# Gated linear attention, dilated window attention and two squared-ReLU MLPs

A Trainium2 kernel in Tile, and a series of changes to it. Each change is traced through the code, then its result is given.

The kernel keeps the residual `xr` in SBUF, except while it is parked in `xsp` for part of `phase_c`, as eight 128-row blocks of 1056 columns and works through it in three column chunks. The activations that `mm3` multiplies are held as a high and a low float32r half in `opH` and `opL`, and `mm3` adds three products per block into a `pj` bank of PSUM, which `resid` or an `evac` function then empties. Norms and attention steps are Python generators: each `tick` advances the head of `self.queue` once (twice on every sixth tick while `self.every` is 6) and every generator in `self.lanes` once, so the order in which their instructions are traced follows from counting ticks. Semaphores are generated from the traced order of accesses to each tile. Pools are opened and closed with exit stacks, and a pool opened later takes the space of a closed one as the tiles there are released.

## The inputs

The reference program's inputs, by name, type and shape:

~~~text
x_prompt: float32 [1, 1024, 1024]
x_sample: float32 [8, 4, 1024]
state_hgrn: float32 [1, 8, 8, 128, 128]
cache_win1_kv: float32 [8, 128, 2, 2, 128]
cache_win2_kv: float32 [8, 512, 2, 2, 128]
cache_win3_kv: float32 [8, 2048, 2, 2, 128]
a_norm: float32 [1, 1024]
a_w_in: float32 [1, 1024, 4096]
a_lb_logits: float32 [1, 1024]
a_out_norm: float32 [1, 1024]
a_w_out: float32 [1, 1024, 1024]
kv_norm: float32 [1024]
w_kv: float32 [1024, 1536]
k_norm: float32 [3, 128]
b_norm: float32 [1, 1024]
b_w_q: float32 [1, 1024, 3072]
q_norm: float32 [1, 3, 128]
b_w_o: float32 [1, 1024, 1024]
mlp_norm: float32 [2, 1024]
mlp_w_up: float32 [2, 1024, 4096]
mlp_w_down: float32 [2, 4096, 1024]
~~~

## The kernel

This version passes the check below. Parts that the changes do not touch are left out, as marked.

~~~python
from collections import deque
from contextlib import ExitStack
import numpy as np
import concourse.bacc as bacc
import concourse.bass as bass
import concourse.tile as tile
from concourse import mybir
from concourse.bass_utils import run_bass_kernel_spmd
F32 = mybir.dt.float32
F32R = mybir.dt.float32r
U8 = mybir.dt.uint8
AF = mybir.ActivationFunctionType
ALU = mybir.AluOpType
AX = mybir.AxisListType
PSUM = bass.MemoryType.PSUM
P = 128
KD = 8
NT = 1056
NP_ = 1024
NS = 32
CW = 352
NCH = 3
CHUNKS = tuple(slice(i * CW, (i + 1) * CW) for i in range(NCH))
MLPCH = (slice(0, 384), slice(384, 768), slice(768, 1056))
PW = 384
NEED = (8, 16, 24)
EPS = 1e-6
LEVELS = (64, 32, 16, 8, 4, 2, 1)
GS = 4
DIL = (1, 4, 16)
SCALE = 128.0 ** -0.5
NEG = -1e30
WAIT = 3
SWAP = [(i + 16) % 32 for i in range(32)]
G_A, G_AO, G_M0, G_M1, G_KV, G_B = range(6)
def view(t, off, *dims):
    return bass.AP(t.tensor, t.offset + off, [t.ap[0], *([s, n] for s, n in dims)])
class Kern:
    def __init__(self, nc, tc, aps, ctx):
        self.nc, self.tc, self.a, self.ctx = nc, tc, aps, ctx
        self.const = ctx.enter_context(tc.tile_pool(name="const", bufs=1))
        self.rs = ctx.enter_context(tc.tile_pool(name="rs", bufs=2))
        self.op = [self.const.tile([P, KD, NT], F32R, name=n) for n in ("opH", "opL")]
        self.chunks = CHUNKS
        self.wp = ctx.enter_context(tc.tile_pool(name="wp", bufs=2))
        self.pp = ctx.enter_context(tc.tile_pool(name="pp", bufs=4, space=PSUM))
        self.pg = ctx.enter_context(tc.tile_pool(name="pg", bufs=4, space=PSUM))
# ... lines 48 to 56 left out
    def bank(self):
        return self.pg.tile([P, 512], F32, name="g")
    def ld(self, pool, name, shape, dt=F32):
        t = pool.tile(shape, dt, name=name)
        self.nc.sync.dma_start(t, self.a[name])
        return t
    def consts0(self):
        nc, c = self.nc, self.const
        nc.scalar.preload_act_table_set("natural_log_exp_and_others")
        self.onesD = c.tile([P, P], F32, name="onesD")
        nc.vector.memset(self.onesD, 1.0 / 1024)
        self.onesH = c.tile([P, P], F32, name="onesH")
        nc.vector.memset(self.onesH, 1.0 / 128)
        self.eps = c.tile([P, 1], F32, name="eps")
        nc.vector.memset(self.eps, EPS)
        self.gains = self.ld(c, "gains", [P, 6, KD])
    def open_res(self):
        self.rctx = ExitStack()
        p = self.rctx.enter_context(self.tc.tile_pool(name=f"res{self.wi}", bufs=1, side="right", reuse_waits="tile"))
        self.xr = p.tile([P, KD, NT], F32, name="xr")
    def close_res(self):
        self.rctx.close()
# ... lines 79 to 89 left out
        def mlp(layer):
            up = lambda g, js: q.extend((a["w_up"][layer, g * GS + j], None, False) for j in js)
            up(0, range(GS))
            for g in range(ng - 1):
                up(g + 1, (0,))
                q.extend((a["w_dn"][layer, g, i], None, False, True) for i in range(GS))
                up(g + 1, range(1, GS))
            q.extend((a["w_dn"][layer, ng - 1, i], None, i in (1, 2)) for i in range(GS))
# ... lines 98 to 105 left out
    def _prep(self, i):
# ... lines 107 to 109 left out
        def pair(hi, lo, j, raw):
            nc.scalar.activation(hi[:, j:j + 4, :], raw, AF.Copy)
            nc.gpsimd.tensor_tensor(lo[:, j:j + 4, :], raw, hi[:, j:j + 4, :].bitcast(F32), op=ALU.subtract)
        with self.tc.high_priority(offset=400 if i > 1 else 0):
            if x == "q":
                hi, lo = (self.cp.tile([P, NP_], F32, name="q", bufs=6).bitcast(F32R).rearrange("p (k m) -> p k m", m=P)
                          for _ in range(2))
            else:
                hi = pool.tile([P, 8, P], F32R, name="whi" + s)
                lo = pool.tile([P, 8, P], F32R, name="wlo" + s)
            raws = []
            for j in (0, 4):
                raw = (self.wx if x is True and self.rawx else self.wp).tile([P, 4, P], F32, name="wraw")
# ... lines 123 to 128 left out
        if two:
            with self.tc.high_priority(offset=20):
                sh = self.wx.tile([P, 8, P], F32R, name="whix")
                sl = self.wx.tile([P, 8, P], F32R, name="wlox")
                (a11, a12), (a21, a22) = ((r[:, :2], r[:, 2:]) for r in raws)
                t, u = (self.wx.tile([P, 4, P], F32, name="wsum") for _ in range(2))
# ... lines 135 to 142 left out
    def wahead(self, i):
        if i < len(self.wq) and i not in self.wt and not (self.wq[i][2] == "q" and not self.merged or
                                                                (self.wq[i][2] in (True, "p") or self.wq[i][3:]) and self.wx is None):
            self._prep(i)
    def wnext(self):
        i = self.wi
        self.wi += 1
        self.wahead(i)
        self.wahead(i + 1)
        return self.wt.pop(i)
    def mm3(self, ps, w, x, ks):
        nc = self.nc
        (wh, wl), (xh, xl) = w, x
        for i, (kw, kx) in enumerate(ks):
            nc.tensor.matmul(ps, wh[:, kw, :], xh[:, kx, :], start=(i == 0), stop=False)
            nc.tensor.matmul(ps, wh[:, kw, :], xl[:, kx, :], start=False, stop=False)
            nc.tensor.matmul(ps, wl[:, kw, :], xh[:, kx, :], start=False, stop=(i == len(ks) - 1))
            if self.fine and 2 * i + 2 == len(ks):
                self.tick()
    K8 = [(k, k) for k in range(KD)]
    def proj(self, w, ops, evac):
        self.proj_n([w], ops, [evac])
    def proj_n(self, ws, ops, evacs):
        for c in range(NCH):
            for w, evac in zip(ws, evacs):
                ps = self.proj_bank(c)
                self.mm3(ps, w, ops[c], self.K8)
                evac(c, ps)
                self.tick()
    def proj_bank(self, c):
        sl = self.chunks[c]
        return self.pp.tile([P, 512], F32, name="pj")[:, :sl.stop - sl.start]
    def resid(self, m, c, ps):
        x = self.xr[:, m, self.chunks[c]]
        self.nc.vector.tensor_tensor(x, x, ps, op=ALU.add)
    def accum(self, items, ops, chunk_outer):
        todo = [(m, c) for c in range(NCH) for m in items] if chunk_outer else [(m, c) for m in items for c in range(NCH)]
        for (m, w, ks), c in todo:
            ps = self.proj_bank(c)
            self.mm3(ps, w, ops[c], ks)
            self.resid(m, c, ps)
            self.tick()
    def quarter_items(self, tiles, off):
        return [(2 * i + e, t, [(4 * e + k, off + k) for k in range(4)]) for i, t in enumerate(tiles) for e in range(2)]
    def new_ops(self, chunks):
        return [tuple(t[:, :, sl] for t in self.op) for sl in chunks]
    def split(self, c, k, ops, x, pool=False):
        nc = self.nc
        h, l = ops[c]
        nc.scalar.activation(h[:, k, :], x, AF.Copy)
        (nc.gpsimd if pool else nc.vector).tensor_tensor(l[:, k, :], x, h[:, k, :].bitcast(F32), op=ALU.subtract)
    def rstd_of(self, ms, n, rows=P):
        nc = self.nc
        r = self.rs.tile([P, 512], F32, name="rstd")[:rows, :n]
        nc.scalar.activation(r, ms, AF.Ln, bias=self.eps[:rows, 0:1])
        nc.scalar.activation(r, r, AF.Exp, scale=-0.5)
        return r
    def open_norm(self):
        self.nctx = ExitStack()
        p = self.nctx.enter_context(self.tc.tile_pool(name=f"nrm{self.wi}", bufs=6, reuse_waits="tile"))
        self.tmp = lambda n: p.tile([P, PW], F32, name="tmp")[:, :n]
        self.sq = self.tmp
        self.acc = lambda n: p.tile([P, PW], F32, name="sqacc", bufs=1)[:, :n]
    def norm(self, gi, ops, need, gaps=(3, 3, 2), hp=0):
        nc = self.nc
        steps = 0
        for c, sl in enumerate(self.chunks_of(ops)):
            n = sl.stop - sl.start
            ac = self.acc(n)
            for k in range(KD):
                while steps < need[c] - (KD - 1 - k):
                    yield
                    steps += 1
                with self.tc.high_priority(offset=hp):
                    if k == 0:
                        nc.scalar.activation(ac, self.xr[:, 0, sl], AF.Square)
                    else:
                        t = self.sq(n)
                        nc.scalar.activation(t, self.xr[:, k, sl], AF.Square)
                        nc.vector.tensor_tensor(ac, ac, t, op=ALU.add)
            for _ in range(gaps[c]):
                yield
                steps += 1
            with self.tc.high_priority(offset=hp):
                ps = self.bank()[:, :n]
                nc.tensor.matmul(ps, self.onesD, ac, start=True, stop=True)
                r = self.rstd_of(ps, n)
                for k in range(KD):
                    t = self.tmp(n)
                    xk = self.xr[:, k, sl]
                    if gi is None:
                        nc.vector.tensor_tensor(t, xk, r, op=ALU.mult)
                    else:
                        nc.vector.scalar_tensor_tensor(t, xk, self.gains[:, gi, k:k + 1], r, op0=ALU.mult, op1=ALU.mult)
                    self.split(c, k, ops, t, pool=(k % 3 != 0))
    def chunks_of(self, ops):
        return CHUNKS if ops[0][0].shape[-1] == CW else MLPCH
    def phase_a(self):
        nc, tc, a = self.nc, self.tc, self.a
        for c in range(NCH):
            for k in range(0, KD, 2):
                nc.sync.dma_start(self.xr[:, k:k + 2, c * CW:(c + 1) * CW], a["xP"][c, :, k:k + 2, :])
            self.wahead(c)
        c = self.const
        lbl = self.ld(c, "lb", [P, KD])
        self.ident = self.ld(c, "ident", [P, P])
        e = c.tile([P, 3, KD], F32, name="lbt")
        nc.vector.tensor_tensor(e[:, 0], lbl, lbl, op=ALU.subtract)
        nc.scalar.activation(e[:, 0], e[:, 0], AF.Exp)
        nc.vector.reciprocal(e[:, 1], e[:, 0])
        nc.vector.tensor_tensor(e[:, 0], e[:, 0], e[:, 1], op=ALU.mult)
        nc.vector.tensor_tensor(e[:, 1], e[:, 0], e[:, 0], op=ALU.subtract)
        nc.vector.tensor_scalar(e[:, 2], e[:, 1], -1.0, 1.0, op0=ALU.mult, op1=ALU.add)
        self.lb, self.omlb = e[:, 1], e[:, 2]
        ctx = ExitStack()
        s1 = ctx.enter_context(tc.tile_pool(name="gla1", bufs=1, reuse_waits="tile"))
        gp = self.gp = ctx.enter_context(tc.tile_pool(name="gla", bufs=2, reuse_waits="tile"))
        self.tmp = lambda n: gp.tile([P, 512], F32, name="lv", bufs=5)[:, :n]
        acc = gp.tile([P, NT], F32, name="og", bufs=1)
        accs = [acc[:, sl] for sl in CHUNKS]
        self.acc = lambda n: accs.pop()
        sqs = gp.tile([P, NT], F32, name="vT", bufs=1)
        sqs = [sqs[:, sl] for sl in CHUNKS] * KD
        self.sq = lambda n: sqs.pop()
        ops = self.new_ops(CHUNKS)
        norm = self.norm(G_A, ops, (0, 0, 0), (0, 1, 1), 150)
        next(norm)
        self.lanes.append(norm)
        self.mb = self.ld(s1, "mb", [P, 12])
        self.masks = s1.tile([P, 1920], U8, name="masks")
        self.A = s1.tile([P, 512], F32, name="A")
        nc.gpsimd.memset(self.A, 0.0)
        self.reset = self.ld(s1, "reset", [P, 480])
        self.so = s1.tile([P, 8, NS], F32, name="s_o")
        hp = lambda: tc.high_priority(offset=300)
        def ev_to(t):
            def ev(c, ps):
                with hp():
                    nc.scalar.activation(t[:, c * CW:(c + 1) * CW], ps, AF.Copy)
            return ev
        def sigmoid(x, mul):
            for c in range(NCH):
                x_ = x[:, c * CW:(c + 1) * CW]
                n = gp.tile([P, CW], F32, name="sg")
                nc.vector.scalar_tensor_tensor(n, x_, -1.0, x_, op0=ALU.mult, op1=ALU.min)
                nc.scalar.activation(n, n, AF.Exp)
                nc.scalar.activation(n, n, AF.Ln, bias=1.0)
                o = n if mul else x_
                nc.vector.scalar_tensor_tensor(o, x_, 0.0, n, op0=ALU.min, op1=ALU.subtract)
                nc.scalar.activation(o, o, AF.Exp)
                if mul:
                    nc.vector.tensor_tensor(x_, x_, n, op=ALU.mult)
        def ev_f(h, b, kt, lf):
            def ev(c, ps):
                sl = slice(c * CW, (c + 1) * CW)
                with hp():
                    f = gp.tile([P, CW], F32, name="fr")
                    nc.scalar.activation(f, ps, AF.Copy)
                n = gp.tile([P, CW], F32, name="fn", bufs=1)
# ... lines 302 to 322 left out
        def gate(h, og):
            self.proj(self.wnext(), ops, ev_to(og))
            sigmoid(og, False)
            nc.gpsimd.tensor_copy(self.so[:, h, :], og[:, NP_:])
        self.fine = True
        for h in range(8):
            b = gp.tile([P, NT], F32, name="b")
            kt = gp.tile([P, NT], F32, name="k")
            q = gp.tile([P, NT], F32, name="q")
            lf = gp.tile([P, NT], F32, name="lf", bufs=1)
            if h == 0:
                w = [self.wnext(), self.wnext()]
                self.proj_n(w, ops, [ev_f(h, b, kt, lf), ev_to(q)])
                for i in range(4):
                    mt = gp.tile([P, 512], F32, name="lv", bufs=5)[:, :480]
# ... lines 338 to 344 left out
            vT = gp.tile([P, NT], F32, name="vT", bufs=1)
            self.proj(self.wnext(), ops, ev_to(vT))
            if h % 4 == 0:
                new = [gp.tile([P, 4, NS], F32, name=f"s_{n}", bufs=1) for n in "bkqv"]
            for d, s in zip(new, (b, kt, q, vT)):
                nc.gpsimd.tensor_copy(d[:, h % 4, :], s[:, NP_:])
            og = gp.tile([P, NT], F32, name="og", bufs=1)
            self.queue.append(self.gla(h, b, kt, q, vT, og))
            if h == 3:
                self.lanes.append(self.gla_sample(0, new))
        gate(7, og)
        self.lanes.append(self.gla_sample(1, new))
        self.chunks = MLPCH
        ops = self.new_ops(MLPCH)
        def part(hs):
            for c, sl in enumerate(MLPCH):
                if c == 2:
                    for h in hs:
                        t = self.xr[:, h, NP_:]
                        nc.vector.tensor_tensor(t, t, self.so[:, h, :], op=ALU.mult)
                for k in hs:
                    self.split(c, k, ops, self.xr[:, k, sl])
                nc.sync.dma_start(self.xr[:, hs.start:hs.stop, sl], a["xT"][:, hs.start:hs.stop, sl])
        part(range(4))
        self.accum(self.quarter_items([self.wnext(), self.wnext()], 0), ops, False)
        self.drain()
        self.fine = False
        part(range(4, 8))
        ctx.close()
        self.open_norm()
        self.lanes.append(self.norm(G_M0, ops, NEED, (3, 3, 0), 100))
        ctx = ExitStack()
        self.wx = ctx.enter_context(tc.tile_pool(name="wxA", bufs=4, reuse_waits="tile"))
        self.rawx = True
        items = self.quarter_items([self.wnext(), self.wnext()], 4)
        items += [(4 + i, self.wnext(), self.K8) for i in range(4)]
        self.rawx = False
        self.accum(items, ops, True)
        ctx.close()
        self.wx = None
        return ops
    def gla_levels(self, b, kt, q, levels, A):
        nc = self.nc
        nc.gpsimd.memset(A, 0.0)
        for h in levels:
            lv_t = self.gp.tile([P, P], F32, name="slv", bufs=2)[:, :]
            r = lambda t: t.rearrange("p (n w) -> p n w", w=2 * h)
            lv, bv, kv, qv = r(lv_t), r(b), r(kt), r(q)
            nc.gpsimd.tensor_tensor(lv, bv, bv[:, :, h - 1:h].to_broadcast([P, 64 // h, 2 * h]), op=ALU.subtract)
            nc.scalar.activation(lv[:, :, h:], lv[:, :, h:], AF.Exp)
            nc.scalar.activation(lv[:, :, :h], lv[:, :, :h], AF.Exp, scale=-1.0)
            nc.vector.tensor_tensor(lv[:, :, h:], lv[:, :, h:], qv[:, :, h:], op=ALU.mult)
            nc.vector.tensor_tensor(lv[:, :, :h], lv[:, :, :h], kv[:, :, :h], op=ALU.mult)
            yield
            ps = self.bank()[:, :P]
            nc.tensor.matmul(ps, lv_t, lv_t, start=True, stop=True)
            m = self.masks[:, 256 * LEVELS.index(h):][:, :64]
            nc.vector.copy_predicated(r(A)[:, :, h:], m.rearrange("p (n w) -> p n w", w=h), r(ps)[:, :, h:])
        ps = self.bank()[:, :P]
        nc.tensor.matmul(ps, kt, q, start=True, stop=True)
        nc.vector.copy_predicated(A, self.masks[:, 1792:], ps)
    def transp(self, dst, src, n, w=P):
        nc = self.nc
        ps = self.bank()
        for c in range(n):
            nc.tensor.transpose(ps[:w, c * P:(c + 1) * P], src[:, c * w:(c + 1) * w], self.ident)
        nc.scalar.activation(dst, ps[:w, :n * P].rearrange("p (c t) -> p c t", t=P), AF.Copy)
    def decays(self, b, kt, q):
        nc, gp = self.nc, self.gp
        r = lambda x: x.rearrange("p (c t) -> p c t", t=4)
        kd = gp.tile([P, P], F32, name="slv", bufs=2)[:, :]
        nc.gpsimd.tensor_tensor(r(kd), r(b)[:, :, 3:4].to_broadcast([P, 32, 4]), r(b), op=ALU.subtract)
        nc.scalar.activation(kd, kd, AF.Exp)
        nc.vector.tensor_tensor(kd, kd, kt, op=ALU.mult)
        qe = gp.tile([P, P], F32, name="sqe", bufs=1)
        nc.scalar.activation(qe, b, AF.Exp)
        ebl = gp.tile([P, 32], F32, name="sebl", bufs=1)
        nc.gpsimd.tensor_copy(ebl, r(qe)[:, :, 3])
        nc.vector.tensor_tensor(qe, qe, q, op=ALU.mult)
        return kd, qe, ebl
    def level(self, h, b, kt, q):
        nc = self.nc
        lv = self.gp.tile([P, 512], F32, name="lv", bufs=5)[:, :]
# ... lines 428 to 434 left out
        km = self.gp.tile([P, 256], F32, name="lk", bufs=3)[:, :]
# ... lines 436 to 450 left out
    def chunk_decays(self, b, kt, q):
        nc, gp = self.nc, self.gp
        r = lambda t: t.rearrange("p (d n w) -> p d n w", d=2, w=P)
        kd = gp.tile([P, 512], F32, name="lv", bufs=5)[:, :]
# ... lines 455 to 457 left out
        qe = gp.tile([P, 512], F32, name="lv", bufs=5)[:, :]
        nc.scalar.activation(qe, b, AF.Exp)
        ebl = gp.tile([P, 4], F32, name="ebl")
# ... lines 461 to 463 left out
    def gla(self, h, b, kt, q, vT, og):
        nc, gp, a = self.nc, self.gp, self.a
        vt = gp.tile([P, 8, P], F32, name="vt8", bufs=1)
# ... lines 467 to 469 left out
        def ahead(n):
            for i in range(max(made, default=-1) + 1, min(n + 1, 16)):
                hs = slice(i // 8 * 512, i // 8 * 512 + 512)
                x = b[:, hs], kt[:, hs], q[:, hs]
                made[i] = self.level(LEVELS[i % 8], *x) if i % 8 < 7 else self.chunk_decays(*x)
        ahead(1)
        yield
        S = None
        for half in range(2):
            sl = slice(half * 512, half * 512 + 512)
            kh, qh = kt[:, sl], q[:, sl]
            A = self.A[:, :]
# ... lines 482 to 494 left out
            kdT = gp.tile([P, 4, P], F32, name="kdT", bufs=1)
# ... lines 496 to 502 left out
            for c in (0, 2, 1, 3):
                s = slice(c * P, (c + 1) * P)
                states.append((c, s, S))
                Sn = gp.tile([P, P], F32, name="S", bufs=5)
# ... lines 507 to 511 left out
                S = Sn
# ... lines 513 to 531 left out
    def squares(self, o, n, small=False):
        nc, gp = self.nc, self.gp
        osb, sq = (gp.tile([P, P], F32, name="slv", bufs=2) for _ in range(2)) if small else (
            gp.tile([P, 4, P], F32, name="kdT", bufs=1).rearrange("p c t -> p (c t)"),
            gp.tile([P, 512], F32, name="lv", bufs=5))
        with self.tc.high_priority(offset=100):
            nc.scalar.activation(sq, o[:, :n], AF.Square)
            nc.scalar.activation(osb, o[:, :n], AF.Copy)
        return osb, sq
    def head_rstd(self, sq, n):
        ms = self.bank()[:, :n]
        self.nc.tensor.matmul(ms, self.onesH, sq, start=True, stop=True)
        return self.rstd_of(ms, n)
    def gla_sample(self, g, new):
        nc, gp, a = self.nc, self.gp, self.a
        if g == 1:
            whole = []
            for j, (n, k) in enumerate((("b", 2), ("k", 2), ("q", 2), ("lf", 1))):
                t = gp.tile([P, NT], F32, name=n, bufs=k)
# ... lines 551 to 555 left out
        vt = gp.tile([P, 1, P], F32, name="svt", bufs=1)
        self.transp(vt, vT, 1)
        A = gp.tile([P, P], F32, name="sA", bufs=1)[:, :]
# ... lines 559 to 563 left out
        kdT = gp.tile([P, 1, P], F32, name="skd", bufs=1)
        self.transp(kdT, kd, 1)
        ot = gp.tile([P, P], F32, name="ot", bufs=1)
        yield
        for i in range(4):
            vm = gp.tile([P, 2, P], F32, name="vm", bufs=1)
# ... lines 570 to 572 left out
            for j in range(0, 4, 2):
                if g == 0:
                    st = [gp.tile([P, 2, P], F32, name="st", bufs=2) for _ in range(2)]
# ... lines 576 to 578 left out
                else:
                    st = [t[:, bs, :] for t in whole[j:j + 2]]
                ps = self.bank()
                for x in range(2):
                    r = slice(32 * (j + x), 32 * (j + x) + 32)
                    nc.tensor.matmul(ps[r, :256], qe[:, r], st[x].rearrange("p b v -> p (b v)"),
                                     start=True, stop=True, tile_position=(0, r.start))
                u = self.bank()
                for x in range(2):
                    km = gp.tile([P, P], F32, name="km")
                    nc.scalar.activation(km, kdT[:, 0, :], AF.Copy, scale=self.mb[:, 8 + j + x:9 + j + x])
                    nc.tensor.matmul(u[:, 256 * x:256 * x + 256], km, vm.rearrange("p b v -> p (b v)"), start=True, stop=True)
                    e = 8 * (j + x) + 2 * i
                    nc.gpsimd.tensor_tensor(st[x], st[x], ebl[:, e:e + 2][:, :, None].to_broadcast([P, 2, P]), op=ALU.mult)
                for x in range(2):
                    nc.vector.tensor_tensor(st[x], st[x], u[:, 256 * x:256 * x + 256].rearrange("p (b v) -> p b v", b=2), op=ALU.add)
                    if g == 0:
                        nc.sync.dma_start(a["st_s"][j + x, :, bs, :], st[x])
                r = slice(32 * j, 32 * j + 64)
                for k in range(2):
# ... lines 599 to 602 left out
                    else:
                        nc.vector.scalar_tensor_tensor(ot[r], pk, m, ot[r], op0=ALU.mult, op1=ALU.add)
                yield
        if g == 1:
            for j in range(4):
                nc.sync.dma_start(a["st_s"][4 + j], whole[j])
        o = self.bank()
        nc.tensor.matmul(o[:, :P], vt[:, 0, :], A, start=True, stop=False)
        nc.tensor.matmul(o[:, :P], ot, self.ident, start=False, stop=True)
        osb, sq = self.squares(o, P, True)
        yield
        r = self.head_rstd(sq, P)
        nc.vector.tensor_tensor(osb, osb, r, op=ALU.mult)
        nc.vector.tensor_tensor(self.xr[:, hs, NP_:], osb.rearrange("p (h t) -> p h t", t=NS),
                                self.gains[:, G_AO, hs][:, :, None].to_broadcast([P, 4, NS]), op=ALU.mult)
    def mlp(self, layer, ops, after=None):
        nc, tc = self.nc, self.tc
        NG = 32 // GS
        ctx = ExitStack()
        self.wx = ctx.enter_context(tc.tile_pool(name=f"wxm{layer}", bufs=2, reuse_waits="tile"))
        hpool = self.hp = ctx.enter_context(tc.tile_pool(name=f"mlp{layer}", bufs=2, reuse_waits="tile"))
        def split(dst, x, pool=False):
            hi, lo = dst
            nc.scalar.activation(hi, x, AF.Copy)
            (nc.gpsimd if pool else nc.vector).tensor_tensor(lo, x, hi.bitcast(F32), op=ALU.subtract)
        def ev_up(hs, hb, j, tmp, last):
            i, e = divmod(j, 2)
            def ev(c, ps):
                n = ps.shape[-1]
                with tc.high_priority(offset=200):
                    r = self.tmp(n)
                    nc.scalar.activation(r, ps, AF.Relu)
                nc.vector.tensor_tensor(r, r, r, op=ALU.mult)
                if c == 2:
                    return split(hs[2 * e + i], r, True)
                tmp[e, c] = r
                sub = lambda x, y: nc.vector.tensor_tensor(x, y, x, op=ALU.subtract)
                h = hb[i]
                if c == 0:
                    split(h[e], r, True)
                elif last:
                    split(h[2 + e], r)
# ... lines 645 to 648 left out
                else:
# ... lines 650 to 654 left out
                    split(h[4], t2)
                    nc.vector.tensor_tensor(t4, t4, t2, op=ALU.subtract)
                    split(h[6], t4)
            return ev
        def hidden(g):
            last = g == NG - 1
            early = (0, 2) if last else (0, 3)
            two = lambda shape, name, bufs: [hpool.tile(shape, F32R, name=name + x, bufs=bufs) for x in "HL"]
            cut = lambda t, k: tuple(x[:, k] for x in t)
            hs, hb = {}, ({}, {})
            a, b = two([P, 1, 288], "h0", 2), two([P, 2, PW], "hp", 2)
            hs[0] = cut(a, 0)
            for n, k in enumerate(early):
                hb[0][k] = cut(b, n)
            def rest():
                a, b, c = two([P, 3, 288], "h", 1), two([P, 5, PW], "hq", 1), two([P, 7, PW], "hb", 1)
                hs.update((k, cut(a, k - 1)) for k in range(1, 4))
                hb[0].update((k, cut(b, n)) for n, k in enumerate(k for k in range(7) if k not in early))
                hb[1].update((k, cut(c, k)) for k in range(7))
            return hs, hb, rest
        def ups(g, js):
            hs, hb, rest, evs = made[g]
            for j in js:
                if j == 1:
                    rest()
                self.proj(self.wnext(), ops, evs[j])
# ... lines 681 to 685 left out
                made[g] = hs, hb, rest, [ev_up(hs, hb, j, tmps[j // 2], g == NG - 1) for j in range(GS)]
                ups(g, (0,))
            if g:
                hs, hb = made.pop(g - 1)[:2]
                if g < NG:
                    for p in range(4):
                        self.down(2 * p, self.wnext(), hs, hb)
            if g < NG:
                ups(g, range(1, GS))
        w = [self.wnext() for _ in range(4)]
        if after:
            self.lanes.append(self.norm(None, after, NEED))
        for c in range(NCH):
            for m in range(8):
                at = lambda k: hs[k] if c == 2 else hb[k % 2][2 * c + k // 2]
                ps = self.proj_bank(c)
                self.mmx(ps, [(w[m // 2], 4 * (m % 2) + k, at(k)) for k in range(4)])
                self.resid(m, c, ps)
                self.tick()
        ctx.close()
        self.wx = None
    def mmx(self, ps, items, start=True, stop=True):
        nc = self.nc
        for i, ((wh, wl), kw, (xh, xl)) in enumerate(items):
            nc.tensor.matmul(ps, wh[:, kw, :], xh, start=start and i == 0, stop=False, skip_group_check=True)
            nc.tensor.matmul(ps, wh[:, kw, :], xl, start=False, stop=False, skip_group_check=True)
            nc.tensor.matmul(ps, wl[:, kw, :], xh, start=False, stop=stop and i == len(items) - 1, skip_group_check=True)
    def down(self, m, ws, hs, hb):
        w, s = ws
        x = lambda i, c: self.xr[:, m + i, self.chunks[c]]
        def prod(ps, w, kw, b, start=False, stop=False):
            self.mmx(ps, [(w, kw + i, hb[i][b]) for i in range(2)], start, stop)
        def add(i, c, ps):
            with self.tc.high_priority(offset=30):
                self.nc.vector.tensor_tensor(x(i, c), x(i, c), ps, op=ALU.add)
        def alone(i):
            ps = self.bank()[:, :288]
            self.mmx(ps, [(w, 4 * i + k, hs[k]) for k in range(4)])
            self.resid(m + i, 2, ps)
        A, B = (self.pp.tile([P, 512], F32, name="pj")[:, :PW] for _ in range(2))
        C = self.bank()[:, :PW]
        prod(A, w, 0, 0, True)
        add(0, 0, A)
        prod(C, w, 2, 1, True, True)
        prod(B, s, 4, 5, True)
        add(0, 0, C)
        add(1, 1, B)
        prod(A, s, 2, 4)
        add(1, 0, A)
        alone(0)
        prod(B, w, 6, 6, stop=True)
        add(1, 0, B)
        prod(A, s, 0, 3)
        add(1, 1, A)
        alone(1)
        prod(A, s, 6, 2, stop=True)
        add(0, 1, A)
    def tick(self):
        for _ in range(2 if self.every and self.ticks % self.every == 0 else 1):
            while self.queue and next(self.queue[0], "end") == "end":
                self.queue.popleft()
        self.ticks += 1
        for lane in list(self.lanes):
            if next(lane, "end") == "end":
                self.lanes.remove(lane)
    def drain(self):
        while self.queue or self.lanes:
            self.tick()
    def phase_c(self, ops):
        nc, tc, a = self.nc, self.tc, self.a
        self.drain()
        self.nctx.close()
        self.chunks = CHUNKS
        for c in range(NCH):
            sl = slice(c * CW, (c + 1) * CW)
            nc.sync.dma_start(a["xsp"][:, :, sl], self.xr[:, :, sl])
        self.close_res()
        cxa, cxb = ExitStack(), ExitStack()
        cp = self.cp = cxa.enter_context(tc.tile_pool(name="att", bufs=2, reuse_waits="tile"))
        cb = self.cb = cxb.enter_context(tc.tile_pool(name="prj", bufs=1, side="right", reuse_waits="tile"))
        self.cos = self.ld(cb, "cos", [32, NT])
        self.sin = self.ld(cb, "sin", [32, NT])
        one = lambda n, s: cp.tile(s, F32, name=n, bufs=1)
# ... lines 769 to 778 left out
        for u in units:
            self.queue.append(self.unit(*u, ops, u == units[0]))
            if u == (1, 0):
                self.lanes.append(self.merge(0, self.to_dram))
        att = self.queue.pop()
        self.drain()
        cxb.close()
        self.open_res()
        self.chunks = MLPCH
        ops = self.new_ops(MLPCH)
        for c, sl in enumerate(MLPCH):
            for i in range(2):
                t = cp.tile([P, 768], F32, name="mu", bufs=1)[:, :2 * (sl.stop - sl.start)].rearrange("p (h t) -> p h t", h=2)
                nc.sync.dma_start(t, a["oT"][:, 2 * i:2 * i + 2, sl])
                nc.scalar.activation(ops[c][0][:, 2 * i:2 * i + 2], t, AF.Copy)
                nc.vector.tensor_tensor(ops[c][1][:, 2 * i:2 * i + 2], t, ops[c][0][:, 2 * i:2 * i + 2].bitcast(F32), op=ALU.subtract)
            nc.sync.dma_start(self.xr[:, :, sl], a["xsp"][:, :, sl])
        def tail():
            yield from att
            yield from self.merge(1, self.to_ops)
        self.queue.append(tail())
        self.every, self.ticks = 6, 0
        self.half_o(ops, 0)
        self.every = 0
        self.acc = lambda n: cp.tile([P, 512], F32, name="us")[:, :n]
        self.sq = self.tmp = lambda n: cp.tile([P, 512], F32, name="pt", bufs=4)[:, :n]
        while not self.merged:
            self.tick()
        w = [self.wnext() for _ in range(4)]
        self.lanes.append(self.norm(G_M1, ops, NEED))
        for c, sl in enumerate(MLPCH):
            while self.merged < -(-min(sl.stop, NP_ + P) // P) * 2 - (c == 2):
                next(self.queue[0])
            for m, t, ks in self.quarter_items(w, 4):
                ps = self.proj_bank(c)
                self.mm3(ps, t, ops[c], ks)
                self.resid(m, c, ps)
                self.tick()
        self.drain()
        cxa.close()
        self.open_norm()
        return ops
    def half_o(self, ops, off):
        for i in range(4):
            w = self.wnext()
            self.accum([(2 * i + e, w, [(4 * e + k, off + k) for k in range(4)]) for e in range(2)], ops, i == 0)
    def nat(self, t, g, lo, hi):
        d = DIL[g]
        if d == 1:
            return t[:, lo:hi]
        return t.rearrange("p (a l) -> p l a", a=d)[:, lo // d:hi // d, :]
    def nat_in(self, t, g):
        d = DIL[g]
        return t if d == 1 else t.rearrange("p (l a) -> p l a", a=d)
# ... lines 833 to 848 left out
    def rot_on(self, x, f, cs, sn, n):
        nc = self.nc
        sw = self.cb.tile([32, 512], F32, name="rsw", bufs=2)[:, :n]
        nc.vector.stream_shuffle(sw, x, SWAP)
        nc.gpsimd.tensor_tensor(f(x), f(x), cs, op=ALU.mult)
        nc.vector.tensor_tensor(f(sw), f(sw), sn, op=ALU.mult)
        nc.vector.tensor_tensor(x, x, sw, op=ALU.add)
    def unit(self, kv, g, ops, first):
        nc, tc, cp, cb, a = self.nc, self.tc, self.cp, self.cb, self.a
        hp = lambda: tc.high_priority(offset=300)
        kt = cp.tile([P, NP_], F32, name="kt")
        vT = cb.tile([P, NP_], F32, name="vT")
        su = cp.tile([P, 5, NS], F32, name="su")
        sv = cp.tile([P, NS], F32, name="sv")
        def span(c):
            lo, hi = c * CW, min(NP_, (c + 1) * CW)
            return lo, hi, hi - lo
        def ev_k(c, ps):
            lo, hi, n = span(c)
            raw = ps
            sq = cb.tile([P, CW], F32, name="hsq")
# ... lines 870 to 878 left out
        def ev_v(c, ps):
            lo, hi, n = span(c)
            with hp():
                nc.scalar.activation(self.nat(vT, g, lo, hi), self.nat_in(ps[:, :n], g), AF.Copy)
                if n < CW:
                    nc.scalar.activation(sv, ps[:, n:], AF.Copy)
# ... lines 885 to 894 left out
        rq = cp.tile([P, 8, 4], F32, name="rq")
        qs = []
        def columns(p, R):
            yield from (None,) * 2
            ps = self.bank()
            for j in range(8):
                nc.tensor.transpose(ps[:, j * 64:(j + 1) * 64], R[:, j * P:(j + 1) * P], self.ident[:64, :64])
            nc.vector.tensor_scalar(rq[:, :, 2 * p:2 * p + 2], ps.rearrange("p (j r x) -> p j r x", r=2, x=32)[:, :, :, 0],
                                    SCALE, None, op0=ALU.mult)
        for p in range(2):
            sqs = [cb.tile([P, 2, CW], F32, name=f"sq{c}") for c in range(NCH)]
            for e in range(2):
                q = cp.tile([P, NP_], F32, name="q", bufs=6)
                def ev_q(c, ps):
                    lo, hi, n = span(c)
                    with hp():
                        nc.scalar.activation(self.nat(q, g, lo, hi), self.nat_in(ps[:, :n], g), AF.Copy, scale=gain)
                        nc.scalar.activation(sqs[c][:, e, :n], ps[:, :n], AF.Square)
                        if n < CW:
                            nc.scalar.activation(su[:, 1 + 2 * p + e, :], ps[:, n:], AF.Copy)
# ... lines 915 to 917 left out
            R = cb.tile([64, NP_], F32, name="R")
# ... lines 919 to 925 left out
            for c in range(NCH):
                lo, hi, n = span(c)
                rows = slice(64 * (c % 2), 64 * (c % 2) + 64)
                r = self.rs.tile([P, 512], F32, name="rstd")[rows, :n]
# ... lines 930 to 932 left out
        sq = cp.tile([P, 4 * NS], F32, name="ssq", bufs=1)
# ... lines 934 to 945 left out
    def attend(self, kv, g, qs, kt, vT, rq, su, sv):
        cp = self.cp
        vt = cp.tile([P, 8, P], F32, name="vt", bufs=1)
# ... lines 949 to 951 left out
        md = cp.tile([P, 8, 4, 2], F32, name="md")
# ... lines 953 to 965 left out
    def window(self, g, j):
        if g == 2:
            return [j], self.band3
        if (g == 0 and j == 0) or (g == 1 and j % 2 == 0):
            return [j], self.band[:, P:]
        return [j - 1, j], self.band
    def att1(self, g, j, qs, kt, rq, md):
# ... lines 973 to 976 left out
        pr = cp.tile([P, 4, 256], F32, name="pr", bufs=2)
        nm = cp.tile([P, 4], F32, name="nm", bufs=3)
# ... lines 979 to 991 left out
    def att2(self, g, j, pr):
        nc, cp = self.nc, self.cp
        pts = []
        for i in range(len(self.window(g, j)[0])):
            ps = self.bank()
            for r in range(4):
                nc.tensor.transpose(ps[:, r * P:(r + 1) * P], pr[:, r, i * P:(i + 1) * P], self.ident)
            pt = cp.tile([P, 512], F32, name="pt", bufs=4)
            nc.scalar.activation(pt, ps, AF.Copy)
            pts.append(pt)
        return pts
    def att3(self, kv, g, j, pts, vt):
# ... lines 1004 to 1010 left out
        us = cp.tile([P, 512], F32, name="us")
# ... lines 1012 to 1035 left out
    def samp(self, kv, g, su, sv):
# ... lines 1037 to 1042 left out
        load = lambda src: (lambda t: (nc.sync.dma_start(t, src), t)[1])(
            cp.tile([P, 2048], F32, name="cc", bufs=1)[:, :src.shape[1]])
        vs = cp.tile([NS, P], F32, name="vs")
# ... lines 1046 to 1061 left out
        S = cp.tile([P, 4, 256], F32, name="pr", bufs=2).rearrange("p a b -> p (a b)")
        m = cp.tile([P, 4], F32, name="sm")
# ... lines 1064 to 1074 left out
        pt, pn = (cp.tile([P, 512], F32, name="pt", bufs=4).rearrange("p (k x) -> p k x", x=P) for _ in range(2))
# ... lines 1076 to 1091 left out
    def coeffs(self, c, m, den, n):
        nc = self.nc
        M, D = c[:, 3, 0], c[:, 3, 1]
        nc.vector.tensor_tensor(M, m[:, 0], m[:, 1], op=ALU.max)
        nc.vector.tensor_tensor(M, M, m[:, 2], op=ALU.max)
        nc.vector.tensor_tensor(c[:, 0], m, M[:, None, :].to_broadcast([P, 3, n]), op=ALU.subtract)
        nc.scalar.activation(c[:, 0], c[:, 0], AF.Exp)
        nc.vector.tensor_tensor(c[:, 1], c[:, 0], den, op=ALU.mult)
        nc.vector.tensor_tensor(D, c[:, 1, 0], c[:, 1, 1], op=ALU.add)
        nc.vector.tensor_tensor(D, D, c[:, 1, 2], op=ALU.add)
        nc.vector.reciprocal(D, D)
        nc.vector.tensor_tensor(c[:, 2], c[:, 0], D[:, None, :].to_broadcast([P, 3, n]), op=ALU.mult)
    def merge(self, kv, put):
        nc, cp, a = self.nc, self.cp, self.a
        m = cp.tile([P, 3, 8, 8], F32, name="mmd", bufs=1)
# ... lines 1107 to 1109 left out
        c = cp.tile([P, 4, 3, 32], F32, name="mc", bufs=1)
        self.coeffs(c, mv[:, 0], mv[:, 1], 32)
        cf = c[:, 2].rearrange("p g (n r) -> p g n r", r=4)
        cs = cp.tile([P, 4, 3, 1], F32, name="mcs", bufs=1)
        us = self.uo[kv][:, :, None, :]
        self.coeffs(cs, us[:, :, :, P], us[:, :, :, P + 1], 1)
        def load(n, half):
            u = (cp.tile([P, 768], F32, name="mu", bufs=1) if kv == 0 else
                 cp.tile([P, NP_], F32, name="kt")[:, :768])
            nc.sync.dma_start(u.rearrange("p (g x) -> p g x", g=3),
                              a["ub"][kv, :, n * P:(n + 1) * P, 2 * half:2 * half + 2].rearrange("g t r d -> t g (r d)"))
            return u.rearrange("p (g r d) -> p g r d", g=3, r=2)
# ... lines 1122 to 1124 left out
        for i, (n, half) in enumerate(items + [(8, 0)]):
# ... lines 1126 to 1128 left out
            R = 2 if n < 8 else 1
            o = cp.tile([P, 2, P], F32, name="mo")
# ... lines 1131 to 1146 left out
    def to_dram(self, src, h, lo):
        _, k, n = src.shape
        t = self.cp.tile([P, 2, P], F32, name="om", bufs=1).rearrange("p a b -> p (a b)")[:, :k * n].rearrange("p (h t) -> p h t", h=k)
        self.nc.scalar.activation(t, src, AF.Copy)
        self.nc.sync.dma_start(self.a["oT"][:, h:h + k, lo:lo + n], t)
    def to_ops(self, src, h, lo):
        _, k, n = src.shape
        dH, dL = (t[:, 4 + h:4 + h + k, lo:lo + n] for t in self.op)
        self.nc.scalar.activation(dH, src, AF.Copy)
        self.nc.vector.tensor_tensor(dL, src, dH.bitcast(F32), op=ALU.subtract)
def trace(nc, tc, aps, stage=99):
    def dbg():
        k.drain()
        k.nctx.close()
        nc.sync.dma_start(aps["dbg"], k.xr)
        k.close_res()
# ... lines 1163 to 1188 left out
def pack_w(w):
    K, N = w.shape
    return np.ascontiguousarray(w.reshape(K // P, P, N // P, P).transpose(2, 1, 0, 3))
def pack_q(w):
    return np.ascontiguousarray(w.reshape(4, P, 4, 2, P).transpose(2, 1, 3, 0, 4).reshape(4, P, 8, P))
def pack_two(w):
    return np.ascontiguousarray(w.reshape(2, 2, P, 4, 2, P).transpose(3, 2, 4, 1, 0, 5).reshape(4, P, 8, P))
def pack_g(g):
    return np.ascontiguousarray(g.reshape(-1, P).T)
# ... lines 1198 to 1270 left out
OUTS = {"st_p": (8, P, P), "st_s": (8, P, 8, P), "k_p": (2, 3, P, NP_), "v_p": (2, 3, P, NP_),
# ... lines 1272 to 1285 left out
def kernel(**inputs):
    d = host_in({k: np.asarray(v) for k, v in inputs.items()})
    nc = bacc.Bacc("TRN2", target_bir_lowering=False, num_devices=1, dynamic_dma_scratch_size=1024)
    aps = {}
    for n, v in d.items():
        aps[n] = nc.dram_tensor(n, v.shape, mybir.dt.from_np(v.dtype), kind="ExternalInput").ap()
    for n, shape in OUTS.items():
        aps[n] = nc.dram_tensor(n, shape, F32, kind="ExternalOutput").ap()
    with tile.TileContext(nc) as tc:
        trace(nc, tc, aps)
    r = run_bass_kernel_spmd(nc, [d], core_ids=[0])
    return host_out(r.results[0])
~~~

## The check

Each version is built for the chip and then run in the instruction-level simulator with its race detector on. The run must end, and the outputs must be finite and agree with the reference within bounds. A version can fail by a data race (a PSUM bank conflict among them), a semaphore race, a deadlock, NaN or inf, wrong values, a read of memory that it has not written, or a refusal by the build. The simulator fills memory that was never written with NaN and refuses most reads of bytes that still belong to an earlier tile. Tile gives a tile its slot at its first write; tiles of one tag take their slots in the order in which the code first writes them, while other ready work may be reordered; a deadlock over slots is found when the kernel is built.

## Change 1, to the kernel above

~~~diff
--- before.py
+++ after.py
@@ -235,6 +235,40 @@
                     else:
                         nc.vector.scalar_tensor_tensor(t, xk, self.gains[:, gi, k:k + 1], r, op0=ALU.mult, op1=ALU.mult)
                     self.split(c, k, ops, t, pool=(k % 3 != 0))
+    def open_scales(self):
+        self.sctx = ExitStack()
+        p = self.sctx.enter_context(self.tc.tile_pool(name=f"sc{self.wi}", bufs=1, side="right", reuse_waits="tile"))
+        self.scale = [p.tile([P, sl.stop - sl.start], F32, name=f"scale{c}") for c, sl in enumerate(MLPCH)]
+    def norm_late(self, gi, ops, need, gaps=(3, 3, 2), hp=0):
+        nc = self.nc
+        steps = 0
+        for c, sl in enumerate(MLPCH):
+            n, r = sl.stop - sl.start, self.scale[c]
+            for k in range(KD):
+                while steps < need[c] - (KD - 1 - k):
+                    yield
+                    steps += 1
+                with self.tc.high_priority(offset=hp):
+                    if k == 0:
+                        nc.scalar.activation(r, self.xr[:, 0, sl], AF.Square)
+                    else:
+                        t = self.sq(n)
+                        nc.scalar.activation(t, self.xr[:, k, sl], AF.Square)
+                        nc.vector.tensor_tensor(r, r, t, op=ALU.add)
+            with self.tc.high_priority(offset=hp + 60):
+                for k in range(KD):
+                    h, l = (t[:, k, :] for t in ops[c])
+                    x, g = self.xr[:, k, sl], self.gains[:, gi, k:k + 1]
+                    nc.scalar.activation(h, x, AF.Copy, scale=g)
+                    nc.vector.scalar_tensor_tensor(l, x, g, h.bitcast(F32), op0=ALU.mult, op1=ALU.subtract)
+            for _ in range(gaps[c]):
+                yield
+                steps += 1
+            with self.tc.high_priority(offset=hp):
+                ps = self.bank()[:, :n]
+                nc.tensor.matmul(ps, self.onesD, r, start=True, stop=True)
+                nc.scalar.activation(r, ps, AF.Ln, bias=self.eps[:, 0:1])
+                nc.scalar.activation(r, r, AF.Exp, scale=-0.5)
     def chunks_of(self, ops):
         return CHUNKS if ops[0][0].shape[-1] == CW else MLPCH
     def phase_a(self):
@@ -372,7 +406,9 @@
         part(range(4, 8))
         ctx.close()
         self.open_norm()
-        self.lanes.append(self.norm(G_M0, ops, NEED, (3, 3, 0), 100))
+        self.open_scales()
+        self.lanes.append(self.norm_late(G_M0, ops, NEED, hp=100))
+        next(self.lanes[-1])
         ctx = ExitStack()
         self.wx = ctx.enter_context(tc.tile_pool(name="wxA", bufs=4, reuse_waits="tile"))
         self.rawx = True
@@ -631,8 +667,8 @@
                 n = ps.shape[-1]
                 with tc.high_priority(offset=200):
                     r = self.tmp(n)
-                    nc.scalar.activation(r, ps, AF.Relu)
-                nc.vector.tensor_tensor(r, r, r, op=ALU.mult)
+                    nc.vector.scalar_tensor_tensor(r, ps, 0.0, self.scale[c], op0=ALU.max, op1=ALU.mult)
+                nc.scalar.activation(r, r, AF.Square)
                 if c == 2:
                     return split(hs[2 * e + i], r, True)
                 tmp[e, c] = r
@@ -692,6 +728,7 @@
                         self.down(2 * p, self.wnext(), hs, hb)
             if g < NG:
                 ups(g, range(1, GS))
+        self.sctx.close()
         w = [self.wnext() for _ in range(4)]
         if after:
             self.lanes.append(self.norm(None, after, NEED))
@@ -805,7 +842,9 @@
         while not self.merged:
             self.tick()
         w = [self.wnext() for _ in range(4)]
-        self.lanes.append(self.norm(G_M1, ops, NEED))
+        self.open_scales()
+        self.lanes.append(self.norm_late(G_M1, ops, NEED))
+        next(self.lanes[-1])
         for c, sl in enumerate(MLPCH):
             while self.merged < -(-min(sl.stop, NP_ + P) // P) * 2 - (c == 2):
                 next(self.queue[0])
@@ -814,7 +853,9 @@
                 self.mm3(ps, t, ops[c], ks)
                 self.resid(m, c, ps)
                 self.tick()
-        self.drain()
+        while self.queue:
+            if next(self.queue[0], "end") == "end":
+                self.queue.popleft()
         cxa.close()
         self.open_norm()
         return ops
~~~

The pre-MLP norm becomes `norm_late`, which writes gain-scaled but unnormalised operands and keeps each chunk's rstd in `self.scale` for `ev_up` to apply, and `phase_c` now drains only `self.queue`. Two things are to be checked: whether `scale2` holds the rstd before the first `ev_up` that reads it, and whether every `cp` tile the lane uses has its last access traced before `cxa.close()`.

In `phase_a` and `phase_c` alike, `next` runs the new lane to its first `yield` with `steps` at 0, so tick t leaves `steps` at t. The loop that follows ticks once per block and chunk, 8 × 3 = 24 times. `NEED` is (8, 16, 24), so at tick 24 chunk 2 gets its `k` = 7 square and its eight operand pairs. Two gap yields follow, and the `onesD` matmul, Ln and Exp on `scale2` are traced when `steps` is 26. In `proj_n` of `mlp`, chunk 0 makes tick 25 and chunk 1 makes tick 26; chunk 2's `evac` comes next and reads the rstd. Chunks 0 and 1 have theirs at `steps` 11 and 19.

From `cp` the `phase_c` lane takes only `t = self.sq(n)`, since the running sum now lives in `self.scale`. Its last `self.sq` call is chunk 2's `k` = 7 at tick 24, inside the loop that precedes `cxa.close()`. Ticks 25 and 26 touch a `bank`, `onesD`, `eps` and `scale2`, none of them in `cp`, and `self.sctx.close()` stands after the last `ups`.

Verdict: it passes the check.

Result: the version passed the check.

## Change 2, on top of change 1

~~~diff
--- before.py
+++ after.py
@@ -844,7 +844,6 @@
         w = [self.wnext() for _ in range(4)]
         self.open_scales()
         self.lanes.append(self.norm_late(G_M1, ops, NEED))
-        next(self.lanes[-1])
         for c, sl in enumerate(MLPCH):
             while self.merged < -(-min(sl.stop, NP_ + P) // P) * 2 - (c == 2):
                 next(self.queue[0])
~~~

The `next(self.lanes[-1])` after the append of `norm_late` in `phase_c` is removed, so the first `tick` starts that generator instead. Two things are to be checked: whether `scale2` has passed its Ln and Exp before the first chunk 2 `ev_up` reads it, and whether all of chunk 2 in `opH` and `opL` is written before the matmuls of `mlp` read it.

The lane now starts at the loop's first `tick`, which stops at the first `yield` with `steps` 0, so tick t leaves `steps` at t − 1. The loop makes 8 × 3 = 24 ticks and `steps` ends at 23. The queue loop advances no lane. In the first `proj` of `mlp`, chunk 0 makes tick 25: `steps` 24, the `k` = 7 square, the operand writes, the first gap yield. Chunk 1 makes tick 26: `steps` 25, the second gap yield. Chunk 2's `ev_up` then multiplies by `self.scale[2]`, and the `onesD` matmul, Ln and Exp come only at tick 27. At that read `scale2` holds each partition's sum of eight squares.

All `k` of chunk 2 in `opH` and `opL` are written at tick 25, before chunk 1 and so ahead of the first `mm3` on `ops[2]`, so the operands are in place.

The hidden block `hs[0]` is thus scaled, before its `Square`, by a sum of squares, and `alone` adds its products to `xr` in columns 768 to 1055: late tokens and samples leave the kernel wrong.

Verdict: it gives wrong values.

Result: the version gave wrong values.

~~~text
output 0 (1, 1024, 1024): relative error 2.332e+02 (under 2e-2 is asked for); farthest at (0, 994, 817): 8838.2998046875 for 0.6511814594268799
output 1 (8, 4, 1024): relative error 4.507e+02 (under 2e-2 is asked for); farthest at (7, 2, 470): 7285.23876953125 for -3.7410168647766113
output 2 (1, 1, 8, 128, 128): relative error 3.835e-06 (under 2e-2 is asked for); farthest at (0, 0, 2, 62, 60): 1.0109388828277588 for 1.0109591484069824
output 3 (1, 8, 8, 128, 128): relative error 3.186e-06 (under 2e-2 is asked for); farthest at (0, 2, 4, 67, 43): -2.359642267227173 for -2.359666585922241
output 4 (1, 128, 2, 2, 128): relative error 5.217e-06 (under 2e-2 is asked for); farthest at (0, 32, 1, 1, 74): -3.5602028369903564 for -3.56024169921875
[cut]
~~~

## Change 3, on top of change 1

~~~diff
--- before.py
+++ after.py
@@ -407,8 +407,7 @@
         ctx.close()
         self.open_norm()
         self.open_scales()
-        self.lanes.append(self.norm_late(G_M0, ops, NEED, hp=100))
-        next(self.lanes[-1])
+        self.lanes.append(self.norm_late(G_M0, ops, NEED, (3, 3, 2), 100))
         ctx = ExitStack()
         self.wx = ctx.enter_context(tc.tile_pool(name="wxA", bufs=4, reuse_waits="tile"))
         self.rawx = True
~~~

In `phase_a`, the `norm_late` lane gets its default gaps spelled out and is no longer advanced once by `next` before `accum` begins. Two things are to be checked: whether the ticks up to the first chunk 2 `ev_up` suffice to turn `scale2` into the rstd, and whether `norm_late` writes each `k` of chunk 2 in `opH` and `opL` before the first `proj` of `mlp` reads it.

The written gaps `(3, 3, 2)` equal the default of `norm_late`, so only the missing `next` changes the order. `accum` has four items from `quarter_items` and four with `self.K8`, over three chunks: 24 ticks. Its first tick only brings the lane to its first `yield`, so `steps` is 23 when `phase_a` returns. Chunk 2 needs `steps` 24 for `k` = 7 and 26 for the Ln and Exp. In `mlp`, chunk 0 of the first `proj` makes tick 25 and chunk 1 makes tick 26, which leaves `steps` at 25. Chunk 2's `ev_up` reads `self.scale[2]` next, one tick short: it is still the per-partition sum of squares.

At tick 25 all eight `k` of chunk 2 are written to `opH` and `opL`, ahead of `mm3` on `ops[2]`, so the matmuls read finished operands.

The first hidden block of layer 0 gets a wrong factor in columns 768 to 1055. `down` adds it to `xr` through `self.resid(m + i, 2, ps)`, and `phase_c` takes that residual onward, so the damage reaches what is computed from those columns after layer 0.

Verdict: it gives wrong values.

Result: the version gave wrong values.

~~~text
output 0 (1, 1024, 1024): relative error 1.175e+01 (under 2e-2 is asked for); farthest at (0, 870, 447): -609.0186767578125 for 1.7846999168395996
output 1 (8, 4, 1024): relative error 2.599e+01 (under 2e-2 is asked for); farthest at (7, 2, 615): -422.61767578125 for 1.4862534999847412
output 2 (1, 1, 8, 128, 128): relative error 3.835e-06 (under 2e-2 is asked for); farthest at (0, 0, 2, 62, 60): 1.0109388828277588 for 1.0109591484069824
output 3 (1, 8, 8, 128, 128): relative error 3.186e-06 (under 2e-2 is asked for); farthest at (0, 2, 4, 67, 43): -2.359642267227173 for -2.359666585922241
output 4 (1, 128, 2, 2, 128): relative error 1.311e+00 (under 2e-2 is asked for); farthest at (0, 120, 0, 1, 41): -3.699983596801758 for 3.050575017929077
[cut]
~~~

## Change 4, on top of change 1

~~~diff
--- before.py
+++ after.py
@@ -853,9 +853,7 @@
                 self.mm3(ps, t, ops[c], ks)
                 self.resid(m, c, ps)
                 self.tick()
-        while self.queue:
-            if next(self.queue[0], "end") == "end":
-                self.queue.popleft()
+        self.drain()
         cxa.close()
         self.open_norm()
         return ops
~~~

In `phase_c`, the loop that empties only `self.queue` is replaced by `self.drain()`, which also runs the `norm_late` lane to its end before `cxa.close()`. Two things are to be checked: whether the tiles of `self.scale` keep their rstd from that drain until the last `ev_up` reads them, and whether the lane's remaining steps at the drain find their `xr` inputs final and their PSUM `bank` slots free.

`open_scales` makes `scale0` to `scale2` once per layer, in a `bufs=1` pool on the right side. The primed lane has `steps` 24 after the loop's 24 ticks, and two ticks of `self.drain()` bring it to 26, where the `onesD` matmul, Ln and Exp turn `scale2` into the rstd and the generator ends. Chunks 0 and 1 were finished at `steps` 11 and 19. Nothing else writes these tiles: `ev_up` only reads them, and `self.sctx.close()` stands after the last `ups`. The rstd therefore stays until its last reader.

The last reads of `xr` by the lane are chunk 2's `k` = 7 square and operand copies. They are traced at tick 24, just after `resid` of block 7 in chunk 2, so that input is final. What the drain adds reads `scale2`, `onesD` and `eps` and takes one `bank`. Each earlier `bank` of the lane is read by its own Ln at once, and `self.merged` had to reach 17 before chunk 2 began, so the merge items are already traced. A slot of `pg` comes free and the lane ends before `cxa.close()`.

Verdict: it passes the check.

Result: the version passed the check.
